# A change to a kernel

A Trainium2 kernel in Tile. Each change is traced through the code before it is run; then its result is given, and at the end why.

## The inputs

From the reference program:

~~~python
D_MODEL = 1024
BATCH = 1
SEQ = 2048
DEPTH = 1
EXPAND = 2
D_MIX = EXPAND * D_MODEL
D_CONV = D_MIX // 2
D_LRU = D_MIX - D_CONV
N_CONV_HEADS = 8
N_LRU_HEADS = 16
LRU_HEAD_DIM = D_LRU // N_LRU_HEADS
SHORT_CONV_WIDTH = 3
LRU_CONV_WIDTH = 4
RG_LRU_C = 8.0
RMS_EPS = 1e-6
IN_COLS = 4 * D_CONV + 2 * D_LRU
kernel_name = "hymba_shortconv_rglru_hybrid"
_drawn_inputs = setup_inputs
def setup_inputs(seed: int = 0) -> dict:
    key = jax.random.key(seed)
    ks = jax.random.split(key, 16)
    f32 = jnp.float32
    x = jax.random.normal(ks[0], (BATCH, SEQ, D_MODEL), f32)
    ln_g = 1.0 + 0.02 * jax.random.normal(ks[1], (D_MODEL,), f32)
    w_in = jax.random.normal(ks[2], (D_MODEL, IN_COLS), f32) * D_MODEL ** -0.5
    conv_w = jax.random.normal(ks[3], (SHORT_CONV_WIDTH, D_CONV), f32) * SHORT_CONV_WIDTH ** -0.5
    lru_conv_w = jax.random.normal(ks[4], (LRU_CONV_WIDTH, D_LRU), f32) * LRU_CONV_WIDTH ** -0.5
    lru_conv_b = 0.02 * jax.random.normal(ks[5], (D_LRU,), f32)
    w_a = jax.random.normal(ks[6], (N_LRU_HEADS, LRU_HEAD_DIM, LRU_HEAD_DIM), f32) * LRU_HEAD_DIM ** -0.5
    b_a = 0.02 * jax.random.normal(ks[7], (D_LRU,), f32)
    w_i = jax.random.normal(ks[8], (N_LRU_HEADS, LRU_HEAD_DIM, LRU_HEAD_DIM), f32) * LRU_HEAD_DIM ** -0.5
    b_i = 0.02 * jax.random.normal(ks[9], (D_LRU,), f32)
    a_init = jax.random.uniform(ks[10], (D_LRU,), f32, minval=0.9, maxval=0.999)
    lam = jnp.log(a_init) - jnp.log1p(-a_init)
    conv_out_g = 1.0 + 0.02 * jax.random.normal(ks[11], (D_CONV,), f32)
    lru_out_g = 1.0 + 0.02 * jax.random.normal(ks[12], (D_LRU,), f32)
    w_out = jax.random.normal(ks[13], (D_MIX, D_MODEL), f32) * D_MIX ** -0.5
    final_g = 1.0 + 0.02 * jax.random.normal(ks[14], (D_MODEL,), f32)
    return {"x": x, "ln_g": ln_g, "w_in": w_in, "conv_w": conv_w,
            "lru_conv_w": lru_conv_w, "lru_conv_b": lru_conv_b,
            "w_a": w_a, "b_a": b_a, "w_i": w_i, "b_i": b_i, "lam": lam,
            "conv_out_g": conv_out_g, "lru_out_g": lru_out_g,
            "w_out": w_out, "final_g": final_g}
def setup_inputs(seed=0):
    import zlib
    import numpy as np
    out = dict(_drawn_inputs(seed))
    spreads = {}
    factors = {'ln_g': 2.87,
     'b_a': 8.0,
     'b_i': 8.0,
     'conv_out_g': 32.34,
     'lru_out_g': 32.691,
     'final_g': 8.26,
     'lru_conv_b': 3.058}
    for name, (base, spread) in spreads.items():
        noise = np.random.default_rng([zlib.crc32(name.encode()), seed]).standard_normal(out[name].shape)
        drawn = base * np.exp(spread * noise) if base else spread * noise
        out[name] = __import__('jax').numpy.asarray(drawn.astype(out[name].dtype))
    for name, factor in factors.items():
        out[name] = (out[name] * factor).astype(out[name].dtype)
    return out
~~~

## The kernel

This version passes the check below. Parts that the changes do not touch are left out, as marked.

~~~python
from contextlib import ExitStack
import numpy as np
import concourse.bass as bass
import concourse.bacc as bacc
import concourse.tile as tile
from concourse import mybir
from concourse.bass_utils import run_bass_kernel_spmd
from concourse.masks import make_identity
from concourse._compat import with_exitstack
F32 = mybir.dt.float32
F32R = mybir.dt.float32r
AF = mybir.ActivationFunctionType
ALU = mybir.AluOpType
P = 128
D = 1024
S = 2048
C = 512
NC = S // C
NB = C // P
KT = D // P
EPS = 1e-6
PE = mybir.EngineType.PE
R = 32
NR = 3 * R
LN_G, CW, LW, LB, BA, BI, CG, LG = 0, 8, 32, 64, 72, 80, 88, 96
NPAR = 104
GB, GC, GX, GG, GLX, GLG = 0, 8, 16, 24, 32, 40
@with_exitstack
def hymba_kernel(ctx: ExitStack, tc: tile.TileContext, x, xt, w_in, par, lamc, w_gate, w_out, final_g, out):
    nc = tc.nc
    tp_ = ctx.enter_context(tc.tile_pool(name="tset", bufs=1))
    sp = ctx.enter_context(tc.tile_pool(name="sset", bufs=7))
    rawp = ctx.enter_context(tc.tile_pool(name="rawp", bufs=8))
    work = ctx.enter_context(tc.tile_pool(name="work", bufs=1))
    const = ctx.enter_context(tc.tile_pool(name="const", bufs=1))
    small = ctx.enter_context(tc.tile_pool(name="small", bufs=1))
    psu = ctx.enter_context(tc.tile_pool(name="psu", bufs=5, space=bass.MemoryType.PSUM))
    pss = ctx.enter_context(tc.tile_pool(name="pss", bufs=2, space=bass.MemoryType.PSUM))
    psn = ctx.enter_context(tc.tile_pool(name="psn", bufs=1, space=bass.MemoryType.PSUM))
    dram = ctx.enter_context(tc.tile_pool(name="dram", bufs=1, space=bass.MemoryType.DRAM))
    yd = [dram.tile([NB, P, 2 * KT, P], F32, name=f"yd{c}") for c in range(NC)]
    rsd = [dram.tile([2, NB, 3 * KT, P], F32, name=f"rsd{h}") for h in range(2)]
    rsx = [dram.tile([NB, P], F32, name=f"rsx{c}") for c in range(2)]
    xnd = [dram.tile([KT, P, C], F32, name=f"xnd{c}") for c in range(2)]
    sd = [dram.tile([7, P, 2, C], F32, name=f"sd{n}") for n in range(3 * KT)]
    so = {(ph, m): dram.tile([7, P, 2, C], F32, name=f"so{ph}{m}") for ph in range(2) for m in range(NB)}
    td = {(t, j): dram.tile([4, P, C], F32, name=f"td{t}{j}") for t in (2, 3) for j in range(NB)}
    od = [dram.tile([P, D], F32, name=f"od{b}") for b in range(S // P)]
    def wt(tag, name, n=2 * C, dt=F32, bufs=1):
        return work.tile([P, n], dt, tag=tag, bufs=bufs, name=name)
    IG, O2, HL = 2, 2, 4
    def piece(name):
        return rawp.tile([P, C], F32, tag="raw", name=name)
    def aux(name):
        return small.tile([P, C], F32, tag="aux", bufs=4, name=name)
    lam = const.tile([P, KT], F32, name="lam")
# ... lines 57 to 62 left out
    pt = const.tile([P, NPAR], F32, name="pt")
    nc.scalar.dma_start(pt, par)
    ident = const.tile([P, P], F32, name="ident")
    make_identity(nc, ident)
    eps = const.tile([P, 1], F32, name="eps")
    nc.vector.memset(eps, EPS)
    warm = const.tile([P, 1], F32, name="warm")
    nc.scalar.activation(out=warm, in_=eps, func=AF.Exp)
    sel = [const.tile([P, NR], F32R, name=f"sel{n}") for n in range(2)]
# ... lines 72 to 79 left out
    inv_hd = const.tile([NR, 1], F32, name="inv_hd")
    nc.vector.memset(inv_hd[:2 * R], 1.0 / 64)
    nc.vector.memset(inv_hd[2 * R:], 1.0 / 128)
    hx = const.tile([P, KT, 4], F32, name="hx")
    hp = const.tile([P, KT, 2], F32, name="hp")
    hl = const.tile([P, KT], F32, name="hl")
    klam = const.tile([P, KT], F32, name="klam")
    nklam = const.tile([P, KT], F32, name="nklam")
    def make_klam():
        w = [small.tile([P, KT], F32, tag=f"kl{j}", name="kl") for j in range(4)]
        neg, s, s2, acc = w
        nc.vector.tensor_scalar(out=neg, in0=lam, scalar1=-1.0, scalar2=None, op0=ALU.mult)
        nc.vector.tensor_tensor(out=s, in0=lam, in1=neg, op=ALU.min)
        nc.scalar.activation(out=s, in_=s, func=AF.Exp)
        nc.scalar.activation(out=warm, in_=eps, func=AF.Sqrt)
        return lambda: klam_rest(neg, s, s2, acc)
# ... lines 96 to 114 left out
    work_on = [None]
    def at(slots, *fs):
        if slots == 0:
            for f in fs:
                f()
        else:
            due.append([slots, fs])
    def tick():
        for item in due:
            item[0] -= 1
        now = [item for item in due if item[0] <= 0]
        due[:] = [item for item in due if item[0] > 0]
        for item in now:
            for f in item[1]:
                f()
        if work_on[0] is not None and next(work_on[0], 0) == 0:
            work_on[0] = None
    def tt(out, a, b, op, eng=None):
        (eng or nc.vector).tensor_tensor(out=out, in0=a, in1=b, op=op)
    def low(v, hl, eng=None):
        tt(hl[1], v, hl[0].bitcast(F32), ALU.subtract, eng)
    def s_tile(dst, i):
        t = sp.tile([P, 2, C], F32R, tag="s", name="s")
        dst[i] = (t[:, 0, :], t[:, 1, :])
        return t
    def s_plan(n, r, dst):
        a11, a12, a21, a22 = r
        t, tiles = {}, {}
        def add(i):
            if i == 2:
                t[2] = aux("s1")
                tt(t[2], a21, a22, ALU.add)
            elif i == 1:
                t[1] = aux("s2")
                tt(t[1], t[2], a11, ALU.subtract)
            elif i == 3:
                tt(a21, a11, a21, ALU.subtract)
            else:
                tt(t[1], a12, t[1], ALU.subtract)
        def val(i):
            return {0: a11, 1: t.get(1), 2: t.get(2), 3: a21, 4: a12, 5: t.get(1), 6: a22}[i]
        def hi(i):
            tiles[i] = s_tile(dst, i)
            nc.scalar.copy(dst[i][0], val(i))
        def lo(i, eng=None):
            low(val(i), dst[i], eng)
            if PLAIN <= n < 3 * KT:
                at(3 if eng else 2, lambda: nc.sync.dma_start(sd[n][i], tiles[i].bitcast(F32)))
        g = nc.gpsimd if PLAIN < n < 3 * KT else None
        return [lambda: (add(2), add(1)),
                lambda: (hi(0), lo(0, g), add(3)),
# ... lines 166 to 171 left out
    PLAIN = 3
    ORDER = (0, 1, 3, 2, 4, 5, 6)
    AFTER = (0, 4, 5, 1, 3, 2, 6)
    BLOCKS = (1, 3, 0, 2)
    def s_loads(src, dst, order=ORDER, at_=ORDER):
        def one(i, q):
            tile_ = s_tile(dst, i)
            nc.sync.dma_start(tile_.bitcast(F32), src[q])
        return [lambda: None] + [lambda i=i, q=q: one(i, q) for i, q in zip(order, at_)]
    home = {i: i for i in range(7)}
    def t_tile(i, j):
        hi = tp_.tile([P, C], F32R, tag=f"th{home[i]}{j}", name="th")
        lo = tp_.tile([P, C], F32R, tag=f"tl{home[i]}{j}", name="tl")
        return hi, lo
    class TPrep:
        def __init__(self, j, r, dst):
            self.j, self.r, self.dst, self.t = j, r, dst, {}
        def val(self, i):
            b11, b12, b21, b22 = (self.r.get(n) for n in range(4))
            return {0: b11, 1: self.t.get(1), 2: self.t.get(2), 3: b12, 4: b21, 5: b22,
                    6: self.t.get(1)}[i]
        def hi(self, i, v=None):
            self.dst[i, self.j] = hl = t_tile(i, self.j)
            nc.scalar.copy(hl[0], self.val(i) if v is None else v)
        def lo(self, i, eng=None, v=None):
            low(self.val(i) if v is None else v, self.dst[i, self.j], eng)
    steps = [(kind, 0, k) for k in range(KT) for kind in "lab"]
    steps += [(kind, 1, k) for kind, k in zip("lablab", (0, 1, 1, 1, 0, 0))]
# ... lines 200 to 202 left out
    X_LATE = (0, 1)
    cols = {"l": (GLX, GLG), "a": (GC, GX), "b": (GB, GG)}
    def set_of(n):
        kind, h, _ = steps[n]
        return h + (2 if kind == "o" else 0)
    def opens(n):
        return n > 0 and set_of(n) != set_of(n - 1)
    def load_z(h, m, zr, wait):
        r = [piece("raw") for _ in range(4)]
        fs = []
        for i in range(2):
            c, b = divmod(2 * m + i, NB)
# ... lines 215 to 218 left out
            def norms(dst, k0, n):
                dst = dst.rearrange("p (k t) -> p k t", k=n)
                if h == 1:
                    nc.sync.dma_start(dst, rs_[b:b + 1, k0:k0 + n, :].broadcast_to((P, n, P)))
                else:
                    for w in range(2):
                        nc.sync.dma_start(dst[w * 64:w * 64 + 64], rs_[b:b + 1, k0 + w * KT:k0 + w * KT + n, :]
                                          .broadcast_to((64, n, P)))
            for q in range(2):
# ... lines 228 to 235 left out
                zq = zq.rearrange("p (k t) -> p k t", k=NB)
                fs.append(lambda zz=zz, zq=zq: tt(zz, zz, zq, ALU.mult))
        if wait is not None:
            for i in range(2):
                at(max(wait + i, 1), *fs[2 * i:2 * i + 2])
        return r, fs
    def load_s(n, d=2):
        kind, h, k = steps[n]
        if kind == "o":
            return load_z(h, k, True, d)[0]
        r = [piece("raw") for _ in range(4)]
        r[1], r[2] = r[2], r[1]
        for i in range(2):
            for q in range(2):
                nc.sync.dma_start(r[2 * i + q], w_in[cols[kind][i] + k, q])
        return r
    hlc = [0]
    def hl_tile(name, n=1):
        hlc[0] += n
        return [wt("hl", name, dt=F32R, bufs=HL) for _ in range(n)]
    def hl_done(n):
        hlc[0] -= n
    place = [0]
    made = set()
    def may():
        p = place[0]
        if 8 <= p <= 12:
            return False
        return hlc[0] < (2 if p >= 20 or p <= 2 else 4)
    def w_blocks(t, j):
        k = j + (3 - t) * KT
        return [w_out[(k + i * NB) * P:(k + i * NB + 1) * P, q * C:(q + 1) * C]
                for i in range(2) for q in range(2)]
    def jobs():
        tjobs = [(t, j) for t in (2, 3) for j in range(NB)]
        for ph, m in ((0, 0), (0, 1), (1, 2), (1, 3)):
            (a11, a12, a21, a22), fs = load_z(ph, m, False, None)
            yield from (None,) * 4
            for f in fs[:2]:
                f()
            yield
            for f in fs[2:]:
                f()
            yield
            if m % 2:
                x_ = aux("s3")
                tt(x_, a11, a21, ALU.subtract)
                tt(a21, a21, a22, ALU.add)
            b = {}
            def blocks():
                if tjobs:
                    b[0] = tjobs.pop(0)
                    b[1] = [piece("traw") for _ in range(4)]
                    for p, src in zip(b[1], w_blocks(*b[0])):
                        nc.sync.dma_start(p, src)
            def sums():
                if b:
                    b11, b12, b21, b22 = b[1]
                    tt(b11, b12, b11, ALU.subtract)
                    tt(b12, b22, b12, ALU.subtract)
            def more():
                if b:
                    b11, b12, b21, b22 = b[1]
                    tt(b22, b22, b11, ALU.subtract)
                    tt(b21, b21, b22, ALU.subtract)
                    to = td[b[0]]
                    at(1, lambda: [nc.sync.dma_start(to[n], v) for n, v in enumerate((b22, b11, b12, b21))])
                    b.clear()
# ... lines 304 to 312 left out
            for n, (i, v, after) in enumerate(items):
# ... lines 314 to 318 left out
                t, = hl_tile("so")
                nc.scalar.copy(t[:, 0:C], v)
                def prev(t=t, i=i, v=v, after=after, dst=so[ph, m]):
                    tt(t[:, C:2 * C], v, t[:, 0:C].bitcast(F32), ALU.subtract)
                    after()
                    at(2, lambda: nc.sync.dma_start(
                        dst[i], t.bitcast(F32).rearrange("p (h c) -> p h c", h=2)))
                    at(3, lambda: hl_done(1))
# ... lines 327 to 340 left out
    class Change:
        def __init__(self, t, dst):
            self.t, self.dst, self.r = t, dst, {}
            old = dict(home)
            for i, was in ((5, 0), (4, 1), (0, 3), (7, 2), (3, 4), (1, 5), (2, 6), (6, 2)):
                home[i] = old[was]
            self.order = [(i, j) for i in (5, 4, 0, 7) for j in range(NB)]
            self.loaded = self.split = 0
        def slot(self, q):
            (self.of_x if self.t == 1 else self.of_w)(q)
        def cut(self, todo):
            for i, j in todo:
                if (i, j) not in self.dst:
                    self.dst[i, j] = t_tile(i, j)
                nc.scalar.copy(self.dst[i, j][0], self.r[i, j])
            for i, j in todo:
                low(self.r[i, j], self.dst[i, j])
        def get(self, i, j, dst):
            b = (0, None, None, None, 2, 3, None, 1)[i]
            self.r[i, j] = dst
            nc.sync.dma_start(dst, xnd[b % 2][j + b // 2 * NB])
        def pair(self, j):
            t2 = wt("hl", "traw", bufs=HL)
            self.get(0, j, t2[:, 0:C])
            self.get(7, j, t2[:, C:2 * C])
        def sums(self, j):
            b11, b12, b21, b22 = (self.r[i, j] for i in (0, 7, 4, 5))
            tt(b11, b12, b11, ALU.subtract)
            tt(b12, b22, b12, ALU.subtract)
            tt(b22, b22, b11, ALU.subtract)
            tt(b21, b21, b22, ALU.subtract)
            for i, v in ((2, b11), (3, b12), (1, b22), (6, b21)):
                self.r[i, j] = v
        def of_x(self, q):
            if q == -4:
                for j in range(NB):
                    self.get(5, j, piece("traw"))
            if q == 0:
                self.pair(0)
                self.pair(1)
            if q == 3:
                for j in range(NB):
                    self.get(4, j, piece("traw"))
                self.pair(2)
                self.pair(3)
            if 9 <= q <= 12:
                self.sums(q - 9)
            self.cut({1: ((5, 0), (5, 1)), 2: ((5, 2), (5, 3)), 4: ((0, 0), (0, 1)), 5: ((4, 0), (4, 1)),
                      6: ((4, 2), (4, 3)), 7: ((0, 2), (0, 3)), 8: ((7, 0), (7, 1)), 9: ((7, 2), (7, 3)),
                      11: ((1, 0),), 12: ((1, 1),), 13: ((1, 2), (1, 3)), 14: ((3, 0), (3, 1)),
                      15: ((3, 2), (3, 3)), 16: ((2, 0), (2, 1)), 17: ((2, 2), (2, 3)),
                      18: ((6, 0),), 19: ((6, 1),), 20: ((6, 2),), 21: ((6, 3),)}.get(q, ()))
        def of_w(self, q):
            if q == -3:
# ... lines 395 to 402 left out
            self.cut({11: ((3, 0), (3, 1)), 12: ((3, 2), (3, 3)), 13: ((1, 0), (1, 1)), 14: ((1, 2), (1, 3)),
                      15: ((2, 0), (2, 1)), 16: ((2, 2), (2, 3)), 18: ((6, 0), (6, 1)),
                      19: ((6, 2), (6, 3))}.get(q, ()))
        def place(self, i):
            for j in range(NB):
                th, tl = self.dst[i, j] = t_tile(i, j)
                self.r[i, j] = tl.bitcast(F32)
                nc.sync.dma_start(self.r[i, j], td[self.t, j][(1, 2, 3, 6).index(i)])
        def load(self, n):
            for i, j in self.order[self.loaded:n]:
                b = {0: 0, 7: 1, 4: 2, 5: 3}[i]
                self.r[i, j] = piece("traw")
                nc.sync.dma_start(self.r[i, j], w_blocks(self.t, j)[b])
            self.loaded = max(n, self.loaded)
    rs0 = [small.tile([P, NB], F32, tag="rs4", bufs=2, name="rs0") for _ in range(2)]
    ss0 = [small.tile([P, NB], F32, tag="ss4", bufs=2, name="ss0") for _ in range(2)]
    def square(b):
        ss = ss0[b // NB][:, b % NB:b % NB + 1]
        if b in (1, 3):
            nc.vector.scalar_tensor_tensor(out=x0[b], in0=x0[b], scalar=1.0, in1=x0[b],
                                           op0=ALU.mult, op1=ALU.mult, accum_out=ss)
        else:
            out = x0[b] if b < NB else sp.tile([P, D], F32, tag="s", name="junk")
            nc.scalar.activation(out=out, in_=x0[b], func=AF.Square, accum_out=ss)
    def root(c, bs=slice(0, NB)):
        nc.scalar.activation(out=rs0[c][:, bs], in_=ss0[c][:, bs], func=AF.Sqrt, scale=1.0 / D, bias=eps)
        nc.vector.reciprocal(out=rs0[c][:, bs], in_=rs0[c][:, bs])
    rsb = {}
    def spread(c):
        rsb[c] = pss.tile([P, C], F32, tag="s", name="rsb")
        for b in range(NB):
            nc.tensor.transpose(rsb[c][:, b * P:(b + 1) * P],
                                rs0[c][:, b:b + 1].broadcast_to((P, P)), ident)
    def scaled_t(c, kt, dst):
        nc.vector.scalar_tensor_tensor(out=dst, in0=dst, scalar=pt[:, LN_G + kt:LN_G + kt + 1], in1=rsb[c],
                                       op0=ALU.mult, op1=ALU.mult)
    spun = [None]
    def spin(n):
        if spun[0] is None:
            spun[0] = psn.tile([P, 2 * KT * R], F32, tag="sums", name="spin")
        for _ in range(n):
            nc.tensor.transpose(spun[0][:, 0:P], ident, ident)
    def turn(kt, dst):
        tp = psu.tile([P, C], F32, tag="u", name="tp")
        for b in range(NB):
            nc.tensor.transpose(tp[:, b * P:(b + 1) * P], x0[NB + b][:, kt * P:(kt + 1) * P], ident)
        nc.scalar.activation(out=dst, in_=tp, func=AF.Copy, scale=pt[:, LN_G + kt:LN_G + kt + 1])
    def second_half():
        rs = [small.tile([P, NB], F32, tag="rs4", bufs=2, name="rs4") for _ in range(2)]
        def rows(c, b, ss):
            t = wt("hl", "xrow", bufs=HL)
            r0 = ((2 + c) * NB + b) * P
            nc.sync.dma_start(t, x[r0:r0 + P, :])
            at(3, lambda: nc.scalar.activation(out=t, in_=t, func=AF.Square, accum_out=ss[:, b:b + 1]))
        def root(c, ss):
            nc.scalar.activation(out=rs[c], in_=ss, func=AF.Sqrt, scale=1.0 / D, bias=eps)
            at(1, lambda: nc.vector.reciprocal(out=rs[c], in_=rs[c]))
            at(3, lambda: nc.sync.dma_start(rsx[c].rearrange("b p -> p b"), rs[c]))
        def cols(c, kt):
            t2 = wt("hl", "xcol", bufs=HL)
            rb, t = t2[:, 0:C], t2[:, C:2 * C]
            nc.sync.dma_start(rb.rearrange("p (b q) -> p b q", b=NB),
                              rsx[c].rearrange("(o b) p -> o b p", o=1).broadcast_to((P, NB, P)))
            nc.sync.dma_start(t, xt[kt * P:(kt + 1) * P, (2 + c) * C:(3 + c) * C])
            at(3, lambda: nc.vector.scalar_tensor_tensor(
                out=t, in0=t, scalar=pt[:, LN_G + kt:LN_G + kt + 1], in1=rb,
                op0=ALU.mult, op1=ALU.mult))
            at(5, lambda: nc.sync.dma_start(xnd[c][kt], t))
        free = [21 * k + s + 2 for k in range(KT) for s in (2, 15, 17, 20) if 21 * k + s > 20]
        ss = [small.tile([P, NB], F32, tag="ss4", bufs=2, name="ss4") for _ in range(2)]
        for c in range(2):
            for b in range(NB):
                at(free.pop(0) - 7, lambda c=c, b=b: rows(c, b, ss[c]))
            at(free[0] - 6, lambda c=c: root(c, ss[c]))
        for c in range(2):
            for kt in range(KT):
                at(free.pop(1) - 7, lambda c=c, kt=kt: cols(c, kt))
    normed = [False, False]
    sums, summed = [None], [0]
    def head_norms(h):
        sm_ = sums[0]
        rt, = hl_tile("rt")
        rh, rl = rt[:, 0:C], rt[:, C:2 * C]
        d = 2 if h else 0
        at(6 + d, lambda: hl_done(1))
        v = {}
        def split():
            nc.scalar.copy(rh, sm_)
            tt(rl, sm_, rh.bitcast(F32), ALU.subtract)
        def add():
            v["ps"] = pss.tile([P, C], F32, tag="s", name="norm_ps")[:NR, 0:KT * R]
            parts = [(n, q) for n in range(2) for q in (rh, rl)]
            for m, (n, q) in enumerate(parts):
                nc.tensor.matmul(v["ps"], sel[n], q[:, (1 - n) * KT * R:(2 - n) * KT * R],
                                 start=m == 0, stop=m == 3)
        def root():
            v["rs"] = aux("hn")[:NR, 0:KT * R]
            nc.vector.transpose(v["rs"], v["ps"])
            nc.scalar.activation(out=v["rs"], in_=v["rs"], func=AF.Sqrt, scale=inv_hd, bias=eps[:NR])
        def store():
            for w in range(3):
                k0 = (w + 1) % 3 * KT
                for q in range(4):
                    p0 = w * R + q * 8
                    nc.sync.dma_start(
                        rsd[h].rearrange("i b k t -> (i b) k t")[:, k0:k0 + KT, q * R:(q + 1) * R],
                        v["rs"][p0:p0 + 8].rearrange("p (k r) -> p k r", k=KT))
            normed[h] = True
        split()
        at(3 + d, add)
        at(4 + d, root)
        at(5 + d, lambda: nc.vector.reciprocal(out=v["rs"], in_=v["rs"]))
        at(5 + d, store)
    def head_sums(h, kt, y):
        if summed[0] == 0:
            sums[0] = psn.tile([P, 2 * KT * R], F32, tag="sums", name="sums")
        nc.vector.tensor_reduce(out=sums[0][:, kt * R:(kt + 1) * R].rearrange("p (q b) -> p q b", q=4),
                                in_=y.rearrange("p (b q a) -> p q b a", q=4, a=R),
                                axis=mybir.AxisListType.X, op=ALU.add, apply_transpose=True)
        summed[0] += 1
        if summed[0] == 2 * KT:
            summed[0] = 0
            at(0 if h else 7, lambda: head_norms(h))
    def finish(d0, h, kt, y, sil, gain):
        def f1():
            nc.vector.scalar_tensor_tensor(out=sil, in0=y, scalar=gain, in1=sil,
                                           op0=ALU.mult, op1=ALU.mult)
        def store():
            for i in range(2):
                nc.sync.dma_start(yd[2 * h + i][:, :, kt, :].rearrange("b p t -> p b t"),
                                  sil[:, i * C:(i + 1) * C].rearrange("p (b t) -> p b t", b=NB))
        at(d0, f1)
        at(d0 + (1 if kt == KT and h == 0 else 2), store)
        at(d0 + 2, lambda: nc.scalar.activation(out=y, in_=y, func=AF.Square))
        at(d0 + 3, lambda: head_sums(h, kt, y))
    def silu(g, late=0):
        sg = [None]
        def f1():
            sg[0] = wt("ig", "sg", bufs=IG)
            nc.scalar.activation(out=sg[0], in_=g, func=AF.Sigmoid)
        at(2 + late, f1)
        at(4 + late, lambda: tt(g, g, sg[0], ALU.mult, nc.gpsimd))
    def load_gate_w(k):
        bd = aux("bd")[:, 0:2 * P].rearrange("p (h m) -> p h m", h=2)
        bh = small.tile([P, 2, P], F32R, tag="bh", name="bh")
        bl = small.tile([P, 2, P], F32R, tag="bl", name="bl")
        nc.sync.dma_start(bd, w_gate[k])
        def part():
            nc.gpsimd.tensor_scalar(out=bh, in0=bd, scalar1=1.0, scalar2=0.0, op0=ALU.mult, op1=ALU.add)
            nc.gpsimd.tensor_tensor(out=bl, in0=bd, in1=bh.bitcast(F32), op=ALU.subtract)
        at(3, part)
        return bh, bl
    LO, HI = slice(0, 64), slice(64, P)
    N2 = 2 * C
    def lru(h, k, late=0, early=0):
# ... lines 558 to 561 left out
        else:
            nc.scalar.copy(o1[:, 0:4], hx[:, k, :])
        v = {}
        lw = [pt[:, LW + 8 * j + k:LW + 8 * j + k + 1] for j in range(4)]
        def c0():
            v["u"] = wt("u", "u")
            nc.scalar.activation(out=v["u"], in_=o1[:, 1:1 + N2], func=AF.Identity, scale=lw[0],
                                 bias=pt[:, LB + k:LB + k + 1])
        def cj(j):
            nc.vector.scalar_tensor_tensor(out=v["u"], in0=o1[:, 1 + j:1 + j + N2], scalar=lw[j],
                                           in1=v["u"], op0=ALU.mult, op1=ALU.add)
        def keep():
            if h == 0:
                nc.scalar.copy(hx[:, k, :], o1[:, N2:N2 + 4])
        def sth():
            v["st"] = st = hl_tile("st", 2)
            at(6, lambda: hl_done(2))
            for j, hi in enumerate((LO, HI)):
                nc.scalar.copy(st[j][hi], v["u"][hi])
        def stl():
            st = v["st"]
            for j, (hi, lo) in enumerate(((LO, HI), (HI, LO))):
                tt(st[j][lo], v["u"][hi], st[j][hi].bitcast(F32), ALU.subtract)
        def gates(i):
            sl = slice(i * C, (i + 1) * C)
            if i == 0:
                v["r"], v["i"] = wt("r", "r"), wt("ig", "i", bufs=IG)
            v["ps"] = ps = []
            for j in range(2):
                ps.append(pss.tile([P, C], F32, tag="s", name="gate"))
                for n in range(2):
                    nc.tensor.matmul(ps[j], v["gw"][n][:, j, :], v["st"][j][:, sl],
                                     start=(n == 0), stop=(n == 1))
        def sigs(i):
            sl = slice(i * C, (i + 1) * C)
            for j, (hi, lo) in enumerate(((LO, HI), (HI, LO))):
                for g_, src, bias in ((v["r"], hi, BA), (v["i"], lo, BI)):
                    nc.scalar.activation(out=g_[hi, sl], in_=v["ps"][j][src], func=AF.Sigmoid,
                                         bias=pt[src, bias + k:bias + k + 1])
        def s0():
            tt(v["u"], v["i"], v["u"], ALU.mult)
        def s1():
            v["T"] = wt("ig", "T", bufs=IG)
            nc.scalar.activation(out=v["T"], in_=v["r"], func=AF.Tanh, scale=nklam[:, k:k + 1])
        def s1b():
            nc.scalar.activation(out=v["r"], in_=v["r"], func=AF.Exp, scale=klam[:, k:k + 1])
        def s2():
            nc.scalar.activation(out=v["T"], in_=v["T"], func=AF.Sqrt)
        def s3():
            nc.vector.scalar_tensor_tensor(out=v["u"], in0=v["r"], scalar=1.0, in1=v["u"],
                                           op0=ALU.add, op1=ALU.mult)
        def s4():
            tt(v["u"], v["T"], v["u"], ALU.mult)
        def s5():
            r = v["r"]
            init = 0.0 if h == 0 else hl[:, k:k + 1]
            nc.vector.tensor_tensor_scan(out=r, data0=r, data1=v["u"], initial=init,
                                         op0=ALU.mult, op1=ALU.add)
            if h == 0:
                nc.vector.tensor_copy(hl[:, k:k + 1], r[:, N2 - 1:N2])
        def out_():
            finish(0, h, KT + k, v["r"], g, pt[:, LG + k:LG + k + 1])
        def gw():
            v["gw"] = load_gate_w(k)
        def put(which, bank, other):
            dst = {11: o1[:, 4:4 + C], 12: o1[:, 4 + C:4 + N2], 21: g[:, 0:C], 22: g[:, C:N2]}[which]
            combine(dst, bank, other)
            if which == 12:
                at(1, c0)
                at(2, lambda: cj(1), lambda: cj(2), keep, gw)
                at(3, lambda: cj(3))
                for slots, *fs in ((5 - early, sth), (6 - early, stl), (8, lambda: gates(0)), (9 - h, lambda: sigs(0)),
                                   (10, lambda: gates(1)), (11 - h, lambda: sigs(1)), (12, s1, s0),
                                   (13, s1b), (14, s2, s3), (15, s4), (16, s5), (17, out_)):
                    at(slots + late, *fs)
            if which == 21:
                silu(g, late)
        return put
    def combine(dst, bank, other):
        if other is None:
            nc.scalar.copy(dst, bank)
        else:
            tt(dst, bank, other, ALU.add)
    tcur = {}
    def conv_a(h, k):
        p = wt("o1", "p", n=N2 + 4)
        xx = {}
        if h == 0:
            at(4, lambda: nc.gpsimd.memset(p[:, 2:4], 0.0))
        else:
            at(4, lambda: nc.scalar.copy(p[:, 2:4], hp[:, k, :]))
        cw = [pt[:, CW + 8 * j + k:CW + 8 * j + k + 1] for j in range(3)]
        def m1():
            tcur["t"] = wt("t", "t")
            nc.scalar.activation(out=tcur["t"], in_=p[:, 2:2 + N2], func=AF.Copy, scale=cw[0])
        def mj(j):
            nc.vector.scalar_tensor_tensor(out=tcur["t"], in0=p[:, 2 + j:2 + j + N2], scalar=cw[j],
                                           in1=tcur["t"], op0=ALU.mult, op1=ALU.add)
        def keep():
            if h == 0:
                nc.scalar.copy(hp[:, k, :], p[:, 2 + N2:4 + N2])
        def put(which, bank, other):
            if which in (11, 12):
                combine(p[:, 4:4 + C] if which == 11 else p[:, 4 + C:4 + N2], bank, other)
            else:
                xx[which] = aux("xx")
                combine(xx[which], bank, other)
            if which == 12:
                at(1, lambda: tt(p[:, 4 + C:4 + N2], p[:, 4 + C:4 + N2], xx[22], ALU.mult))
            if which == 21:
                tt(p[:, 4:4 + C], p[:, 4:4 + C], xx[21], ALU.mult)
                at(1, m1)
                at(2, lambda: mj(1), lambda: mj(2), keep)
        return put
    def conv_b(h, k):
        g = wt("o2", "gb", bufs=O2)
        def put(which, bank, other):
            t = tcur["t"]
            if which == 11 and other is None:
                tt(t[:, 0:C], bank, t[:, 0:C], ALU.mult)
            elif which == 11:
                tt(other, bank, other, ALU.add)
                tt(t[:, 0:C], other, t[:, 0:C], ALU.mult)
            elif which == 12 and other is None:
                tt(t[:, C:N2], bank, t[:, C:N2], ALU.mult)
            elif which == 12:
                tt(other, bank, other, ALU.add)
                tt(t[:, C:N2], other, t[:, C:N2], ALU.mult)
            else:
                combine(g[:, 0:C] if which == 21 else g[:, C:N2], bank, other)
            if which == 21:
                silu(g)
                finish(5 if h and k == KT - 1 else 6, h, k, t, g, pt[:, CG + k:CG + k + 1])
        return put
    fg = [None]
    sm_u2, sm_q1 = [None], [None]
    def outp(ph, m):
        ob = [wt("hl", "ob", bufs=HL) for _ in range(2)]
        xr = {}
        if ph == 1 and m == 2:
            fg[0] = wt("t", "fg")
            nc.sync.dma_start(fg[0], final_g.rearrange("(o d) -> o d", o=1).broadcast_to((P, D)))
        def load(i):
            tb = 2 * m + i
            xr[i] = wt("ig", "xr", bufs=IG) if i == 0 else wt("o2", "xr", bufs=O2)
            nc.sync.dma_start(xr[i], x[tb * P:(tb + 1) * P, :] if ph == 0 else od[tb])
        def row(i):
            xo = wt("o1", "xo", n=N2 + 4)[:, 0:D]
            tb = 2 * m + i
            nc.sync.dma_start(xo, x[tb * P:(tb + 1) * P, :])
            return lambda: tt(xr[i], xr[i], xo, ALU.add)
        def rows(first, i):
            load(i)
            first.append(row(i))
        last = ph == 1 and m == 1
        if ph == 1 and m in X_LATE:
            add = []
            order = (1, 0) if last else (0, 1)
# ... lines 720 to 726 left out
        def fin(i):
            tb = 2 * m + i
            if ph == 0 and m in X_LATE:
                at(2, lambda: nc.sync.dma_start(od[tb], ob[i]))
                return
# ... lines 732 to 735 left out
            ss = small.tile([P, 2], F32, tag="ss", bufs=4, name="ss")
            rs = small.tile([P, 1], F32, tag="rs", bufs=4, name="rs")
            def f1():
                nc.scalar.activation(out=xr[i], in_=ob[i], func=AF.Square, accum_out=rs)
                nc.scalar.activation(out=rs, in_=rs, func=AF.Sqrt, scale=1.0 / D, bias=eps)
            def f2():
                nc.vector.reciprocal(out=rs, in_=rs)
                nc.vector.scalar_tensor_tensor(out=ob[i], in0=ob[i], scalar=rs, in1=fg[0],
                                               op0=ALU.mult, op1=ALU.mult)
            def f3():
                nc.sync.dma_start(out[tb * P:(tb + 1) * P, :], ob[i])
# ... lines 747 to 750 left out
        def put(which, bank, other):
            i, d = which // 10 - 1, which % 10 - 1
            combine(ob[i][:, d * C:(d + 1) * C], bank, other)
            if which == 12:
                fin(0)
            if which == 21:
                fin(1)
        half = [slice(d * C, (d + 1) * C) for d in range(2)]
        sq = [small.tile([P, 4], F32, tag="sq", bufs=2, name="sq") for _ in range(2)] if last else None
        def square(i, d, n):
            nc.scalar.activation(out=xr[i][:, half[d]], in_=ob[i][:, half[d]], func=AF.Square,
                                 accum_out=sq[i][:, n:n + 1])
        def bias(i):
            nc.vector.tensor_scalar(out=sq[i][:, 1:2], in0=sq[i][:, 0:1], scalar1=1.0 / D, scalar2=EPS,
                                    op0=ALU.mult, op1=ALU.add)
        def root(i):
            rs = sq[i][:, 3:4]
            nc.scalar.activation(out=rs, in_=sq[i][:, 2:3], func=AF.Sqrt, scale=1.0 / D, bias=sq[i][:, 1:2])
            nc.vector.reciprocal(out=rs, in_=rs)
        def store(i, d, eng):
            tb = 2 * m + i
            eng.dma_start(out[tb * P:(tb + 1) * P, half[d]], ob[i][:, half[d]])
        def scaled(i, d):
            nc.vector.scalar_tensor_tensor(out=ob[i][:, half[d]], in0=ob[i][:, half[d]], scalar=sq[i][:, 3:4],
                                           in1=fg[0][:, half[d]], op0=ALU.mult, op1=ALU.mult)
            store(i, d, nc.sync)
# ... lines 777 to 802 left out
    def mm(bank, S_, T_, i, j, start, stop, more=False, k=None):
        sh, sl = S_[i]
        th, tl = T_[i if k is None else k, j]
        js = slice(j * P, (j + 1) * P)
        for n, (a, b) in enumerate(((sh, th), (sh, tl), (sl, th))):
            nc.tensor.matmul(bank, a[:, js], b, start=start and n == 0, stop=stop and n == 2,
                             skip_group_check=more)
    def bank(s=False):
        if s:
            return pss.tile([P, C], F32, tag="s", name="bank")
        return psu.tile([P, C], F32, tag="u", name="bank")
    def sm(tag):
        return small.tile([P, C], F32, tag=tag, name=tag)
    N = len(steps)
    T = {}
# ... lines 818 to 820 left out
    def load_next(n, d=2):
        if n < N:
# ... lines 823 to 825 left out
            if kind == "o":
                src = so[h, k] if (h, k) in made else None
            elif h == 1 and (k > 0 or kind == "l"):
                src = sd[3 * k + "lab".index(kind)]
            order = {}
# ... lines 831 to 835 left out
    def prep(n, s):
        if n < N:
            plan[n][s]()
    ENG = mybir.EngineType
    g = nc.gpsimd
    with tc.manual_schedule(engines={ENG.PE, ENG.Activation, ENG.DVE, ENG.Pool, ENG.SP}):
        spin(50)
        klam_ = make_klam()
        tr = [{} for _ in range(NB)]
        raw0 = [wt("hl", "traw", bufs=HL) for _ in range(NB)]
        for j in range(NB):
            for i in range(2):
                tr[j][2 * i] = raw0[j][:, i * C:(i + 1) * C]
            for n, tag in ((1, "tl6"), (3, "th6")):
                tr[j][n] = tp_.tile([P, C], F32, tag=f"{tag}{j}", name="traw")
        def get_xt(j):
            nc.sync.dma_start(raw0[j].rearrange("p (i t) -> p i t", i=2),
                              xt.rearrange("(i k p) t -> k p i t", i=2, p=P)[j, :, :, 0:C])
        def get_row(b):
            nc.sync.dma_start(x0[b], x[b * P:(b + 1) * P, :])
# ... lines 856 to 869 left out
        for j in range(NB):
            nc.sync.dma_start(tr[j][1], xt[j * P:(j + 1) * P, C:2 * C])
            if j == 0:
                Wr.append(load_s(1))
        Sp = [{} for _ in range(PLAIN)]
        S0 = {}
        def s_hi(m, i, cast=None):
            t = s_tile(Sp[m], i)
            if m == 0:
                S0[i] = t
            if cast is None:
                nc.scalar.copy(Sp[m][i][0], Wr[m][i])
            else:
                cast(out=Sp[m][i][0], in_=Wr[m][i])
        def s_lo(m, i, eng=None):
            low(Wr[m][i], Sp[m][i], eng)
        Tp = [TPrep(j, tr[j], T) for j in range(NB)]
        def first(j):
            for i in range(2):
                scaled_t(0, j + i * NB, tr[j][2 * i])
        for b in range(NB):
            square(b)
# ... lines 892 to 905 left out
        s_lo(0, 3)
        c11, c21 = bank(), bank()
        def rows(*bs):
            for b in bs:
                square(b)
            n0, n1 = bs[0] - NB, bs[-1] - NB + 1
            root(1, slice(n0, n1))
            for b in bs:
                nc.vector.tensor_scalar(out=x0[b][:, C:], in0=x0[b][:, C:], scalar1=rs0[1][:, b - NB:b - NB + 1],
                                        scalar2=None, op0=ALU.mult)
        for j in range(NB):
            if j + 1 < NB:
                first(j + 1)
                for i in (0, 4):
                    Tp[j + 1].hi(i)
                Tp[j + 1].lo(0)
                Tp[j + 1].lo(4, g)
            if j:
                rows(*((4,), (5,), (6, 7))[j - 1])
            for cc, aa in ((c11, 0), (c21, 2)):
                mm(cc, Sp[0], T, aa, j, j == 0, False, k=0)
                mm(cc, Sp[0], T, aa + 1, j, False, j == NB - 1, k=4)
        def second(j):
            scaled_t(1, j, tr[j][1])
            turn(j + NB, tr[j][3])
            B12 = T[3, j] = t_tile(3, j)
            nc.scalar.copy(B12[0], tr[j][1])
            Tp[j].hi(5)
            low(tr[j][1], B12)
            Tp[j].lo(5, g)
        spread(1)
        second(0)
        c12, c22 = bank(), bank()
        for j in range(NB):
            if j + 1 < NB:
                second(j + 1)
                s_hi(1, j)
                s_lo(1, j)
            if j == 2:
                put = lru(0, 0, 3, 3)
                put(11, c11, None)
                put(21, c21, None)
            for cc, aa in ((c12, 0), (c22, 2)):
                mm(cc, Sp[0], T, aa, j, j == 0, False, k=3)
                mm(cc, Sp[0], T, aa + 1, j, False, j == NB - 1, k=5)
        Wr.append(load_s(2))
        for i in range(4):
            nc.sync.dma_start(sd[0][i], S0[i].bitcast(F32))
        put(22, c22, None)
        put(12, c12, None)
        s_hi(1, 3)
        s_lo(1, 3)
        klam_()
        second_half()
        bits = []
        def bit(j):
            b11, b12, b21, b22 = (tr[j][n] for n in range(4))
            def copy(i, v):
                T[i, j] = t_tile(i, j)
                nc.scalar.copy(T[i, j][0], v)
            return [lambda: tt(b11, b12, b11, ALU.subtract),
                    lambda: (copy(2, b11), tt(b12, b22, b12, ALU.subtract)),
                    lambda: (tt(b22, b22, b11, ALU.subtract), low(b11, T[2, j])),
                    lambda: (copy(1, b22), last(j), low(b22, T[1, j]))]
        t6 = {}
        def last(j):
            t6[j] = aux("t6") if j == 3 else sm(("q1", "u2", "rr")[j])
            tt(t6[j], tr[j][2], tr[j][3], ALU.subtract)
        for j in range(NB):
            bits += bit(j)
        def do_bits(n):
            for f in bits[:n]:
                f()
            del bits[:n]
        def plain(m, order, after):
            cc = {}
            for s, which in enumerate(order):
                cc[which] = bank()
                aa, (ku, kl) = (0, 2)[which // 10 - 1], ((0, 4), (3, 5))[which % 10 - 1]
                for part in range(2):
                    tick()
                    after(2 * s + part)
                    for j in range(NB):
                        mm(cc[which], Sp[m], T, aa + part, j, part == 0 and j == 0,
                           part == 1 and j == NB - 1, k=(ku, kl)[part])
                yield which, cc[which]
        def after1(s):
            i = {2: 2, 3: 3, 5: 0, 7: 1}.get(s)
            if i is not None:
                s_hi(2, i)
            do_bits(2)
            if i is not None:
                s_lo(2, i)
        put = conv_a(0, 0)
        kept = {}
        for which, b in plain(1, (11, 12, 22, 21), after1):
            if which == 12:
                kept[12] = b
            else:
                put(which, b, None)
            if which == 22:
                put(12, kept[12], None)
        load_next(3)
        def after2(s):
            do_bits(2)
            if s in (1, 2, 3, 4, 6, 7):
                prep(3, (0, 1, 2, 3, 0, 4, 5)[s - 1])
            if s >= 4:
                j = s - 4
                for i, v in ((3, tr[j][1]), (6, t6[j])):
                    T[i, j] = t_tile(i, j)
                    nc.scalar.copy(T[i, j][0], v)
                for i, v in ((3, tr[j][1]), (6, t6[j])):
                    low(v, T[i, j])
        put = conv_b(0, 0)
        for which, b in plain(2, (22, 12, 11, 21), after2):
            put(which, b, None)
        load_next(4)
        pend = None
        for n in range(PLAIN, N):
            kind, h, k = steps[n]
            S_ = Sn[n]
            last = n + 1 == N
            new = not last and set_of(n + 1) != set_of(n)
            soon = n + 2 < N and set_of(n + 2) != set_of(n + 1)
            put = lru(h, k, 2) if opens(n) and kind == "l" else consumer[kind](h, k)
            if n == 3 * KT + 6:
                work_on[0] = jobs()
            if opens(n):
                cc = {}
                for s, (which, i, t) in enumerate(((12, 1, 5), (22, 3, 5), (11, 1, 4), (21, 3, 4),
                                                   (11, 0, 0), (12, 0, 7), (22, 2, 7), (21, 2, 0))):
                    tick()
                    change.slot(8 + s)
                    if s in (0, 3, 4, 6):
                        prep(n + 1, (3, 4, 5, 6)[(0, 3, 4, 6).index(s)])
                    first = which not in cc
                    if first:
                        cc[which] = bank()
                    for j in range(NB):
                        mm(cc[which], S_, T, i, j, first and j == 0, not first and j == NB - 1, k=t)
                    if not first:
                        put(which, cc[which], None)
                    if s == 4:
                        load_next(n + 2, 4)
                continue
            late = opens(n - 1)
            bk = {}
            slots = (0, 6) + ORDER[1:] if not late else AFTER
            for s in range(6 if late else 8 if new or last else 7):
                i = slots[s]
                place[0] = {"l": 0, "a": 7, "b": 14}.get(kind, 0) + s
                tick()
                if soon and s == 3:
                    T2 = {}
                    change = Change(set_of(n + 2), T2)
                if soon and s > 3:
                    change.slot(s - 8)
                if new:
                    change.slot(s)
                if late:
                    change.slot(16 + s)
                    if s == 0:
                        prep(n, 7)
                elif n > 0 and opens(n - 2):
                    if s == 0:
                        prep(n, 5)
                        prep(n, 6)
                    elif s == 2:
                        prep(n, 7)
                elif s == 0:
                    prep(n, 6)
                elif s == 2:
                    prep(n, 7)
                if new and s > 0:
                    if s in (1, 3, 4, 5):
                        prep(n + 1, (1, 3, 4, 5).index(s) + 1)
                    elif s > 5:
                        prep(n + 2, s - 5)
                elif s > 0:
                    prep(n + 1, s - 1)
                if s == 3:
                    load_next(n + 2, 3 if late else 4)
                if s == 1 and not late:
                    if pend is not None:
                        S6, B, put0, u20 = pend
                        alone = B is None
                        if alone:
                            B = bank()
                        for j in range(NB):
                            mm(B, S6, T, 6, j, alone and j == 0, j == NB - 1, not alone)
                        put0(21, B, u20)
                        pend = None
                    continue
                b = {0: "A", 1: "A", 2: "A", 5: "D" if late else "A", 3: "B", 6: "B", 4: "C"}[i]
                first = b not in bk
                if first:
                    bk[b] = bank()
                for j in range(NB):
                    mm(bk[b], S_, T, i, j, first and j == 0, j == NB - 1, not first)
                if i == 0:
                    q1 = sm_q1[0] = sm("q1")
                    nc.scalar.copy(q1, bk["A"])
                elif i == 1:
                    u2 = sm_u2[0] = sm(("u2", "rr")[n % 2])
                    nc.scalar.copy(u2, bk["A"])
                elif i == 2:
                    rr = sm(("rr", "u2")[n % 2])
                    nc.scalar.copy(rr, bk["A"])
                    put(22, bk["B"], rr)
                    if late:
                        put(12, bk["D"], rr)
                elif i == 4:
                    put(11, bk["C"], q1)
                elif i == 5 and not late:
                    put(12, bk["A"], None)
                elif i == 6:
                    put(21, bk["B"], u2)
            if new:
                T = T2
            elif not last:
                pend = (S_, bk["B"], put, u2)
        while due:
            tick()
_OUT_SHAPE = (1, S, D)
def _columns(a):
    a = np.asarray(a).reshape(-1, KT, P)
    return a.transpose(2, 0, 1).reshape(P, -1)
def kernel(**inputs):
# ... lines 1135 to 1157 left out
    for name, v in host.items():
        v = np.ascontiguousarray(v)
        arrays[f"in_{name}_dram"] = v
        args.append(nc.dram_tensor(f"in_{name}_dram", v.shape, mybir.dt.from_np(v.dtype),
                                   kind="ExternalInput").ap())
    args.append(nc.dram_tensor("out_0_dram", (S, D), F32, kind="ExternalOutput").ap())
# ... lines 1164 to 1168 left out
~~~

## The check

Each version is built for the chip and then run in the instruction-level simulator with its race detector on. The run must end, and the outputs must be finite and agree with the reference within bounds. A version can fail by a data race, a semaphore race, a deadlock, NaN or inf, wrong values, a read of memory that it has not written, or a refusal by the build. The simulator fills memory that was never written with NaN and refuses most reads of bytes that still belong to an earlier tile. Tile gives a tile its slot at its first write; tiles of one tag take their slots in the order in which the code first writes them, while other ready work may be reordered; a deadlock over slots is found when the kernel is built. The race detector takes semaphore waits and drains, with what follows from them, as order. Queue order serves between TensorE's matmuls and transposes, except in the row-tile case below; on another engine it does not order a compute instruction's write after an earlier compute instruction's read, whatever the distance. It also counts as data races, when nothing orders them, two engines on one PSUM bank and 32-partition quadrant, reads included; two matmuls from different row tiles of one tiling mode into one bank and quadrant; and two Pool instructions in which different Q7 cores both read or both write the same 16 partitions, the cores being counted from each operand's start partition. A wait on an engine's compute instruction covers its earlier compute instructions. Most reads of SBUF or PSUM bytes last written under another tensor's name are refused, padding included.

## Change 1, to the kernel above

~~~diff
--- before.py
+++ after.py
@@ -633,7 +633,7 @@
                 for slots, *fs in ((5 - early, sth), (6 - early, stl), (8, lambda: gates(0)), (9 - h, lambda: sigs(0)),
                                    (10, lambda: gates(1)), (11 - h, lambda: sigs(1)), (12, s1, s0),
                                    (13, s1b), (14, s2, s3), (15, s4), (16, s5), (17, out_)):
-                    at(slots + late, *fs)
+                    at(slots + late + (early - 1 if early and slots >= 12 else 0), *fs)
             if which == 21:
                 silu(g, late)
         return put
~~~

### Trace

1. The diff has one hunk, inside `put` of `lru`, under `which == 12`. The delay of every entry with `slots >= 12` grows by `early - 1` when `early` is nonzero: `s1, s0`, `s1b`, `s2, s3`, `s4`, `s5`, `out_`. The `work` tiles used there are `u`, `r`, the two `ig` tiles `i` and `T`, and the gate tile `g`. No shape, index or PSUM allocation changes.

2. Which calls are affected? Printed calls are `lru(0, 0, 3, 3)`, `lru(h, k, 2)` and `consumer[kind](h, k)`. Only the first passes a nonzero `early` in print, giving +2. For it, `slots + late` was 15, 16, 17, 18, 19, 20 and becomes 17, 18, 19, 20, 21, 22. The gate entries (`sth` at 5, `stl` at 6, `gates(0)` at 11, `sigs(1)` at 14) stay put.

3. Tick base: `put(12, c12, None)` runs before `plain(1, ...)`. Call the next tick 1. Each `plain` ticks 4 x 2 = 8 times, so `plain(1)` covers 1 to 8 and `plain(2)` covers 9 to 16. Step n = 3, which is `("l", 0, 1)`, ticks seven times: s = 0 is tick 17, s = 4 is tick 21, s = 6 is tick 23.

4. Is the scan chain still in order? `s1` and `s0` at 17, `s1b` 18, `s2, s3` 19, `s4` 20, `s5` 21, `out_` 22. All moved by the same amount, and `sigs(1)` at 14 precedes them. The data dependences keep their order.

5. Does `u` collide? It has one slot. The next `u` is made by `c0` of `lru(0, 1)`. Its `put(12)` comes at i = 5, which is s = 6 after tick 23, so `c0` is at tick 24. The last reader of the old `u` is `s5` at 21. That closes it. `r` is next written by `sigs(0)` at tick 32, while the old reads end with `head_sums` at 22 + 3 = 25.

6. Does `ig` (two slots) collide? First writes are: the first `sg` at 5, `i` at 11 and later, `T` at 17, and `sg` of `conv_b` at 18, since its `put(21)` follows tick 16. `T` takes the slot of the first `sg`, read by the Pool multiply at 7. The second `sg` takes the slot of `i`, last read by `s0` at 17, one tick earlier. Order holds with one tick to spare.

7. Does `g` collide? `out_` calls `finish(0, h, KT + k, v["r"], g, ...)`, where `sil` is `g`. `f1` runs at once, in tick 22, and `store` runs one tick later, in 23, by `(1 if kt == KT and h == 0 else 2)`. Formerly these were 20 and 21.

8. The next gate tiles: `conv_b(0, 0)` makes `wt("o2", "gb", bufs=O2)` with `O2 = 2`, first written when its 22 bank is ready after tick 10. The third is the gate of `lru(0, 1)`. The line allocating `g` in `lru` is left out; `g[:, C:N2]` is a gate of the same width, and the special early store for exactly this `kt` fits a two-slot rotation over `o2`.

9. When is that third tile first written? At n = 3, `slots` is `(0, 6) + ORDER[1:]` = (0, 6, 1, 3, 2, 4, 5), so i = 2 falls at s = 4. After tick 21, `put(22, bk["B"], rr)` runs `combine(g[:, C:N2], bank, other)`, a VectorE `tensor_tensor`. Under the old delays, `f1` (20) and `store` (21) were already issued.

10. Now the write after tick 21 needs the slot of `lru(0, 0)`'s gate, whose remaining accessors are `f1` in tick 22, also on VectorE, and the store in tick 23. The other slot holds `gb` of `conv_b(0, 0)`, whose `finish(6, ...)` after tick 16 runs at 22 or later, so it is not free either.

11. Can VectorE pass over the blocked write? `tc.manual_schedule` lists DVE, so its instructions keep the written order, and the Trainium skill's PSUM page states VectorE's queue is strict FIFO. The combine waits for a release that needs `f1`, which stands behind it on the same queue. That is a cycle, not a late arrival.

12. Ranking: the gate slot cycle is met on every schedule, when slots are assigned, before any value is computed. `u`, `r` and `ig` closed. One unseen point is the tag of `g` in `lru`. The forecast is a deadlock over the gate tile's slot.

Verdict before the run: it deadlocks (chance of passing: 6 in 100).

### Result

The version deadlocked.

~~~text
DeadlockException: Deadlock detected!
Tile gl_997 (needed by I-1102, InstTensorTensor from kernel.py::133) is waiting for a slot of tag 'o2' of pool 'work' (bufs=2); all of that tag's slots are held by gb_801, gl_527.
If the tiles on a line above must be live at the same time, raise bufs= for their tag or give some of them another tag.
  line 1164, in kernel: with tile.TileContext(nc) as tc:
~~~

## Trying a fix

Steps 10 and 11 found it: gl_997 is the gate of `lru(0, 1)`, I-1102 its VectorE combine after tick 21, gl_527 the gate of `lru(0, 0)`, gb_801 that of `conv_b(0, 0)`. A repair must issue gl_527's multiply and store by tick 21, without pulling the chain back.

~~~diff
--- before.py
+++ after.py
@@ -533,5 +533,5 @@
                                   sil[:, i * C:(i + 1) * C].rearrange("p (b t) -> p b t", b=NB))
         at(d0, f1)
-        at(d0 + (1 if kt == KT and h == 0 else 2), store)
+        at(d0 + (0 if kt == KT and h == 0 else 2), store)
         at(d0 + 2, lambda: nc.scalar.activation(out=y, in_=y, func=AF.Square))
         at(d0 + 3, lambda: head_sums(h, kt, y))
@@ -634,5 +634,5 @@
                                    (10, lambda: gates(1)), (11 - h, lambda: sigs(1)), (12, s1, s0),
                                    (13, s1b), (14, s2, s3), (15, s4), (16, s5), (17, out_)):
-                    at(slots + late + (early - 1 if early and slots >= 12 else 0), *fs)
+                    at(slots + late + (early - 1 - slots // 17 if early and slots >= 12 else 0), *fs)
             if which == 21:
                 silu(g, late)
~~~

For `lru(0, 0)` the chain keeps ticks 17 to 21. `out_` also falls in 21, behind `s5` in the list, and with `d0` 0 both `f1` and the store follow at once, before the put that needs the slot. The sync queue now meets the store sooner, but for its data it waits only for written VectorE work. `Square` moves to 23 and `head_sums` to 24, well before `r` is rewritten at 32. Left-out `early` arguments remain the main risk. Chance of passing: 88 in 100.

The patched version passed the check.

The run confirms the two hunks together, though not on a chip; neither was tested alone. The patch cures the fault: the multiply and the store that free the gate's slot are now issued before the write that needs it. `out_` gives up one of its two added ticks, and the store its one-tick gap after `f1`. "A repair must issue" is too strong: a larger `O2` is another repair, if space allows, and the cycle rests on the multiply, since the store is on the sync queue and not behind the combine. Other `early` arguments in left-out lines were assumed absent.

## Why change 1 failed

When all slots of its tag are held, a tile is first written only after an earlier tile of the tag has given up a slot, and nothing that frees the slot may stand behind that write on an in-order queue. The first half comes from the tools' slot rule, the second from VectorE's strict FIFO and the order kept by `manual_schedule`. In the original kernel `f1` at 20 and the store at 21 were issued before the write.

On a chip. The build stops while the instructions are being ordered, so no program exists and nothing reaches a chip.

The trace in hindsight. The forecast was right, and by the real cause. Steps 9 to 11 decided it.

Step 6 is false in one number: "First writes are: the first `sg` at 5, `i` at 11 and later". The `wt("ig", "i", bufs=IG)` call is at 11, but the first write is in `sigs(0)`, at 9 + 3 = 12. Its conclusion on `ig` is unaffected. Step 9 also writes the tuple one entry short: `(0, 6) + ORDER[1:]` is (0, 6, 1, 3, 2, 4, 5, 6), of which step n = 3 uses the first seven, so i = 2 at s = 4 stands.

Step 8 had to infer the tag of `g`, since the line that allocates it is left out, and the message settles it as `o2`. Step 11 took the meaning of `manual_schedule` from its `engines` list; the deadlock agrees with it. The deadlock did not test the closings on `u`, `r` and `ig`. The patched version keeps the chain from `s1` to `s5` at ticks 17 to 21 and passed, which agrees with them.

To carry over. When a delay in a manually ordered schedule is lengthened, compare the tick of the last access to every rotating tile with the tick at which the later tile that needs its slot is first written (with two slots, the second tile after it, if the tile between still holds the other slot), above all when both accesses sit on one in-order engine.
